# Strassen–Winograd weight sums of the three square projections precomputed to DRAM and streamed back through a three-buffer ring, with smaller statistics matmuls and engine rebalancing

A Trainium2 kernel in Tile, reviewed for correctness before it was run.

## The reference

~~~python
import math
import jax, jax.numpy as jnp
from jax import lax
import numpy as np
D_MODEL = 1024
BATCH = 1
SEQ = 1024
DEPTH = 1
DEC_BATCH = 1
DEC_SEQ = 64
PAST_LEN = 2048
CHUNK = 64
D_MIX = D_MODEL
D_SSM = D_MIX // 2
SSM_GROUP = 16
N_SSM_GROUPS = D_SSM // SSM_GROUP
SSM_STATE = 64
D_ATT = D_MIX - D_SSM
N_HEADS = 4
HEAD_DIM = D_ATT // (2 * N_HEADS)
V_DIM = 2 * HEAD_DIM
D_IN = D_SSM + 3 * D_ATT
N_MEM = 256
N_MEM_HEADS = 4
MEM_HEAD_DIM = D_MODEL // N_MEM_HEADS
D_FF = 2816
Q_BLOCK = 128
EPS = 1e-6
kernel_name = "hymba_s5_diffattn_streaming_step"
F32 = jnp.float32
def rmsnorm(x, g):
    xf = x.astype(F32)
    y = xf * lax.rsqrt(jnp.mean(xf * xf, axis=-1, keepdims=True) + EPS)
    return (y * g.astype(F32)).astype(x.dtype)
def swiglu(x, w_gu, w_d):
    gate, up = jnp.split(x @ w_gu, 2, axis=-1)
    return (jax.nn.silu(gate) * up) @ w_d
def ffn_half(x, g, w_gu, w_d):
    return x + 0.5 * swiglu(rmsnorm(x, g), w_gu, w_d)
def mix_inputs(h, g_mix, w_in):
    z = rmsnorm(h, g_mix) @ w_in
    bsz, L, _ = z.shape
    u = z[..., :D_SSM]
    q = z[..., D_SSM:D_SSM + D_ATT].reshape(bsz, L, N_HEADS, 2, HEAD_DIM)
    k = z[..., D_SSM + D_ATT:D_SSM + 2 * D_ATT].reshape(bsz, L, N_HEADS, 2 * HEAD_DIM)
    v = z[..., D_SSM + 2 * D_ATT:].reshape(bsz, L, N_HEADS, V_DIM)
    return u, q, k, v
def s5_mixer(u, h0_re, h0_im, a_re, a_im, log_dt, b_re, b_im, c_re, c_im, d_skip, w_glu, b_glu):
    bsz, L, _ = u.shape
    lam = lax.complex(a_re.astype(F32), a_im.astype(F32))
    dt = jnp.exp(log_dt.astype(F32))[:, None]
    a_bar = jnp.exp(lam * dt)
    b = lax.complex(b_re.astype(F32), b_im.astype(F32))
    b_bar = ((a_bar - 1.0) / lam)[..., None] * b
    ug = u.astype(F32).reshape(bsz, L, N_SSM_GROUPS, SSM_GROUP)
    bu = jnp.einsum('gph,blgh->blgp', b_bar, ug)
    h0 = lax.complex(h0_re.astype(F32), h0_im.astype(F32))
    bu = bu.at[:, 0].add(a_bar * h0)
    a_seq = jnp.broadcast_to(a_bar, bu.shape)
    def combine(left, right):
        a_l, b_l = left
        a_r, b_r = right
        return a_r * a_l, a_r * b_l + b_r
    _, hs = lax.associative_scan(combine, (a_seq, bu), axis=1)
    c = lax.complex(c_re.astype(F32), c_im.astype(F32))
    y = jnp.einsum('ghp,blgp->blgh', c, hs).real + d_skip.astype(F32).reshape(N_SSM_GROUPS, SSM_GROUP) * ug
    y = jax.nn.gelu(y.reshape(bsz, L, D_SSM))
    y = y * jax.nn.sigmoid(y @ w_glu.astype(F32) + b_glu.astype(F32))
    h_last = hs[:, -1]
    return y.astype(u.dtype), h_last.real, h_last.imag
def alibi_slopes():
    return 2.0 ** (-8.0 * jnp.arange(1, N_HEADS + 1, dtype=F32) / N_HEADS)
def diff_lambda(lq, lk, lam_init):
    lq = lq.astype(F32)
    lk = lk.astype(F32)
    return jnp.exp(jnp.sum(lq[0] * lk[0])) - jnp.exp(jnp.sum(lq[1] * lk[1])) + lam_init
def diff_attend(q, k, v, qpos, kpos, lam, mask):
    kk = k.reshape(k.shape[:3] + (2, HEAD_DIM))
    s = jnp.einsum('bqhme,bkhme->bhmqk', q.astype(F32), kk.astype(F32)) * (HEAD_DIM ** -0.5)
    dist = jnp.abs(qpos[:, None] - kpos[None, :]).astype(F32)
    s = s - alibi_slopes()[None, :, None, None, None] * dist
    if mask is not None:
        s = jnp.where(mask, s, -jnp.inf)
    p = jax.nn.softmax(s, axis=-1)
    w = p[:, :, 0] - lam * p[:, :, 1]
    return jnp.einsum('bhqk,bkhv->bqhv', w, v.astype(F32))
def subln(o, g_subln, lam_init):
    return rmsnorm(o, g_subln) * (1.0 - lam_init)
def diff_attn_prompt(q, k, v, lam, lam_init, g_subln):
    bsz, L = q.shape[:2]
    nblk = L // Q_BLOCK
    kpos = jnp.arange(L)
    qb = q.reshape(bsz, nblk, Q_BLOCK, N_HEADS, 2, HEAD_DIM).swapaxes(0, 1)
    def block(args):
        qi, i = args
        qpos = i * Q_BLOCK + jnp.arange(Q_BLOCK)
        mask = (kpos[None, :] // CHUNK) <= (qpos[:, None] // CHUNK)
        return diff_attend(qi, k, v, qpos, kpos, lam, mask)
    o = lax.map(block, (qb, jnp.arange(nblk)))
    o = o.swapaxes(0, 1).reshape(bsz, L, N_HEADS, V_DIM)
    return subln(o, g_subln, lam_init)
def diff_attn_sample(q, k_new, v_new, k_cache, v_cache, lam, lam_init, g_subln):
    past = k_cache.shape[1]
    n_new = q.shape[1]
    k_all = jnp.concatenate([k_cache, k_new.astype(k_cache.dtype)], axis=1)
    v_all = jnp.concatenate([v_cache, v_new.astype(v_cache.dtype)], axis=1)
    qpos = past + jnp.arange(n_new)
    kpos = jnp.arange(past + n_new)
    o = diff_attend(q, k_all, v_all, qpos, kpos, lam, None)
    return subln(o, g_subln, lam_init)
def merge_groups(y_ssm, y_att, w_out):
    bsz, L = y_ssm.shape[:2]
    cat = jnp.concatenate([y_ssm, y_att.reshape(bsz, L, D_ATT).astype(y_ssm.dtype)], axis=-1)
    return cat @ w_out
def mem_kv(mem, g_mem, w_ck, w_cv):
    bsz = mem.shape[0]
    m = rmsnorm(mem, g_mem)
    mk = (m @ w_ck).reshape(bsz, N_MEM, N_MEM_HEADS, MEM_HEAD_DIM)
    mv = (m @ w_cv).reshape(bsz, N_MEM, N_MEM_HEADS, MEM_HEAD_DIM)
    return mk, mv
def cross_attend(h, g_cross, w_cq, w_co, mk, mv):
    bsz, L, _ = h.shape
    q = (rmsnorm(h, g_cross) @ w_cq).reshape(bsz, L, N_MEM_HEADS, MEM_HEAD_DIM)
    s = jnp.einsum('bqhd,bkhd->bhqk', q.astype(F32), mk.astype(F32)) * (MEM_HEAD_DIM ** -0.5)
    p = jax.nn.softmax(s, axis=-1)
    o = jnp.einsum('bhqk,bkhd->bqhd', p, mv.astype(F32)).reshape(bsz, L, D_MODEL)
    return o.astype(h.dtype) @ w_co
def setup_inputs(seed: int = 0) -> dict:
    key = jax.random.key(seed)
    keys = iter(jax.random.split(key, 48))
    def nrm(shape, scale=1.0):
        return scale * jax.random.normal(next(keys), shape, F32)
    def gain(shape):
        return 1.0 + nrm(shape, 0.02)
    G, P, H = N_SSM_GROUPS, SSM_STATE, SSM_GROUP
    n_idx = jnp.arange(P, dtype=F32)
    inp = {}
    inp["x_prompt"] = nrm((BATCH, SEQ, D_MODEL))
    inp["x_sample"] = nrm((DEC_BATCH, DEC_SEQ, D_MODEL))
    inp["cache_attn_k"] = nrm((DEPTH, DEC_BATCH, PAST_LEN, N_HEADS, 2 * HEAD_DIM))
    inp["cache_attn_v"] = nrm((DEPTH, DEC_BATCH, PAST_LEN, N_HEADS, V_DIM))
    inp["state_s5_re"] = nrm((DEPTH, DEC_BATCH, G, P), 0.5)
    inp["state_s5_im"] = nrm((DEPTH, DEC_BATCH, G, P), 0.5)
    inp["cache_mem_k"] = nrm((DEPTH, DEC_BATCH, N_MEM, N_MEM_HEADS, MEM_HEAD_DIM))
    inp["cache_mem_v"] = nrm((DEPTH, DEC_BATCH, N_MEM, N_MEM_HEADS, MEM_HEAD_DIM))
    inp["mem_prompt"] = nrm((BATCH, N_MEM, D_MODEL))
    inp["g_ffn1"] = gain((DEPTH, D_MODEL))
    inp["w_ffn1_gu"] = nrm((DEPTH, D_MODEL, 2 * D_FF), D_MODEL ** -0.5)
    inp["w_ffn1_d"] = nrm((DEPTH, D_FF, D_MODEL), D_FF ** -0.5)
    inp["g_mix"] = gain((DEPTH, D_MODEL))
    inp["w_in"] = nrm((DEPTH, D_MODEL, D_IN), D_MODEL ** -0.5)
    inp["ssm_a_re"] = -0.5 + nrm((DEPTH, G, P), 0.01)
    inp["ssm_a_im"] = math.pi * n_idx + nrm((DEPTH, G, P), 0.01)
    inp["ssm_log_dt"] = jax.random.uniform(next(keys), (DEPTH, G), F32, math.log(1e-3), math.log(1e-1))
    inp["ssm_b_re"] = nrm((DEPTH, G, P, H), (2 * H) ** -0.5)
    inp["ssm_b_im"] = nrm((DEPTH, G, P, H), (2 * H) ** -0.5)
    inp["ssm_c_re"] = nrm((DEPTH, G, H, P), (2 * P) ** -0.5)
    inp["ssm_c_im"] = nrm((DEPTH, G, H, P), (2 * P) ** -0.5)
    inp["ssm_d"] = nrm((DEPTH, D_SSM))
    inp["w_glu"] = nrm((DEPTH, D_SSM, D_SSM), D_SSM ** -0.5)
    inp["b_glu"] = nrm((DEPTH, D_SSM), 0.01)
    inp["lambda_q"] = nrm((DEPTH, 2, HEAD_DIM), 0.1)
    inp["lambda_k"] = nrm((DEPTH, 2, HEAD_DIM), 0.1)
    inp["g_subln"] = gain((DEPTH, V_DIM))
    inp["w_out"] = nrm((DEPTH, D_MIX, D_MODEL), D_MIX ** -0.5)
    inp["g_mem"] = gain((DEPTH, D_MODEL))
    inp["g_cross"] = gain((DEPTH, D_MODEL))
    inp["w_cq"] = nrm((DEPTH, D_MODEL, D_MODEL), D_MODEL ** -0.5)
    inp["w_ck"] = nrm((DEPTH, D_MODEL, D_MODEL), D_MODEL ** -0.5)
    inp["w_cv"] = nrm((DEPTH, D_MODEL, D_MODEL), D_MODEL ** -0.5)
    inp["w_co"] = nrm((DEPTH, D_MODEL, D_MODEL), D_MODEL ** -0.5)
    inp["g_ffn2"] = gain((DEPTH, D_MODEL))
    inp["w_ffn2_gu"] = nrm((DEPTH, D_MODEL, 2 * D_FF), D_MODEL ** -0.5)
    inp["w_ffn2_d"] = nrm((DEPTH, D_FF, D_MODEL), D_FF ** -0.5)
    inp["g_final"] = gain((D_MODEL,))
    return inp
def reference(x_prompt, x_sample, cache_attn_k, cache_attn_v, state_s5_re, state_s5_im,
              cache_mem_k, cache_mem_v, mem_prompt,
              g_ffn1, w_ffn1_gu, w_ffn1_d, g_mix, w_in,
              ssm_a_re, ssm_a_im, ssm_log_dt, ssm_b_re, ssm_b_im, ssm_c_re, ssm_c_im, ssm_d,
              w_glu, b_glu, lambda_q, lambda_k, g_subln, w_out,
              g_mem, g_cross, w_cq, w_ck, w_cv, w_co,
              g_ffn2, w_ffn2_gu, w_ffn2_d, g_final):
    xp, xs = x_prompt, x_sample
    kp_l, vp_l, rep_l, imp_l, mkp_l, mvp_l = [], [], [], [], [], []
    ks_l, vs_l, res_l, ims_l = [], [], [], []
    for l in range(DEPTH):
        lam_init = 0.8 - 0.6 * math.exp(-0.3 * l)
        lam = diff_lambda(lambda_q[l], lambda_k[l], lam_init)
        ssm = (ssm_a_re[l], ssm_a_im[l], ssm_log_dt[l], ssm_b_re[l], ssm_b_im[l],
               ssm_c_re[l], ssm_c_im[l], ssm_d[l], w_glu[l], b_glu[l])
        hp = ffn_half(xp, g_ffn1[l], w_ffn1_gu[l], w_ffn1_d[l])
        up, qp, kp, vp = mix_inputs(hp, g_mix[l], w_in[l])
        zero_state = jnp.zeros((xp.shape[0], N_SSM_GROUPS, SSM_STATE), F32)
        yp_ssm, rep, imp = s5_mixer(up, zero_state, zero_state, *ssm)
        yp_att = diff_attn_prompt(qp, kp, vp, lam, lam_init, g_subln[l])
        hp = hp + merge_groups(yp_ssm, yp_att, w_out[l])
        mkp, mvp = mem_kv(mem_prompt, g_mem[l], w_ck[l], w_cv[l])
        hp = hp + cross_attend(hp, g_cross[l], w_cq[l], w_co[l], mkp, mvp)
        xp = ffn_half(hp, g_ffn2[l], w_ffn2_gu[l], w_ffn2_d[l])
        hs = ffn_half(xs, g_ffn1[l], w_ffn1_gu[l], w_ffn1_d[l])
        us, qs, ks, vs = mix_inputs(hs, g_mix[l], w_in[l])
        ys_ssm, res, ims = s5_mixer(us, state_s5_re[l], state_s5_im[l], *ssm)
        ys_att = diff_attn_sample(qs, ks, vs, cache_attn_k[l], cache_attn_v[l], lam, lam_init, g_subln[l])
        hs = hs + merge_groups(ys_ssm, ys_att, w_out[l])
        hs = hs + cross_attend(hs, g_cross[l], w_cq[l], w_co[l], cache_mem_k[l], cache_mem_v[l])
        xs = ffn_half(hs, g_ffn2[l], w_ffn2_gu[l], w_ffn2_d[l])
        kp_l.append(kp); vp_l.append(vp); rep_l.append(rep); imp_l.append(imp)
        mkp_l.append(mkp); mvp_l.append(mvp)
        ks_l.append(ks); vs_l.append(vs); res_l.append(res); ims_l.append(ims)
    y_prompt = rmsnorm(xp, g_final)
    y_sample = rmsnorm(xs, g_final)
    return (y_prompt, y_sample,
            jnp.stack(kp_l), jnp.stack(vp_l), jnp.stack(rep_l), jnp.stack(imp_l),
            jnp.stack(mkp_l), jnp.stack(mvp_l),
            jnp.stack(ks_l), jnp.stack(vs_l), jnp.stack(res_l), jnp.stack(ims_l))
_drawn_inputs = setup_inputs
def setup_inputs(seed=0):
    import zlib
    import numpy as np
    out = dict(_drawn_inputs(seed))
    spreads = {}
    factors = {'g_ffn1': 5.619,
     'g_mix': 2.85,
     'ssm_a_re': 53.102,
     'b_glu': 200.0,
     'g_subln': 33.839,
     'g_mem': 7.432,
     'g_cross': 36.69,
     'g_ffn2': 22.544,
     'g_final': 19.996,
     'cache_attn_k': 8.0,
     'cache_attn_v': 8.0,
     'ssm_c_re': 20.048,
     'ssm_c_im': 19.694}
    for name, (base, spread) in spreads.items():
        noise = np.random.default_rng([zlib.crc32(name.encode()), seed]).standard_normal(out[name].shape)
        drawn = base * np.exp(spread * noise) if base else spread * noise
        out[name] = __import__('jax').numpy.asarray(drawn.astype(out[name].dtype))
    for name, factor in factors.items():
        out[name] = (out[name] * factor).astype(out[name].dtype)
    return out
~~~

## The kernel before

This version passed the check below.

Parts that the change does not touch are left out, as marked.

~~~python
import math
from collections import deque
from itertools import chain, zip_longest
from contextlib import ExitStack, nullcontext
import concourse.bass as bass
import concourse.tile as tile
from concourse import mybir
from concourse._compat import with_exitstack
F32 = mybir.dt.float32
F32R = mybir.dt.float32r
I32 = mybir.dt.int32
AF = mybir.ActivationFunctionType
ALU = mybir.AluOpType
AX = mybir.AxisListType
P = 128
D = 1024
KT = D // P
NP = 1024
NS = 64
NT = NP + NS
CHS = ((0, 364), (364, 726), (726, 1088))
HT = NT // 2
DFF = 2816
NJ = DFF // P
EPS = 1e-6
LAM_INIT = 0.8 - 0.6 * math.exp(-0.3 * 0)
SLOPES = [2.0 ** (-8.0 * (i + 1) / 4) for i in range(4)]
TS = 8
NC = NT // TS
NCP = NP // TS
NPAIR = 16
S_CHS = ((0, 360), (360, 720), (720, 1088))
NROWS = 36
BIG = 3.0e38
Y_AT = (32, 33, 34, 35)
ORDER = (7, 6, 5, 4, 3, 2, 1, 0)
LAGS = (2, 4, 5)
HEAD_AT = 5
STREAM_AT = 1
LAST = ((0, 256), (256, 640), (640, 896), (896, 1088))
LAST_TILES = ((0, 1), (2, 3, 4), (5, 6), (7, 8))
X_AHEAD = 2
RS1_AT = 4, 7
X4_ACT = True
SQ_ACT = True, True, True, False, True
KEEP0 = 1
X_YIELD = ((4, 7), (1, 2, 3, 4, 5, 7))
ORDERED = False
SKEWS = 5, 4
H2_PAUSE = 3
H3_NAMES = "t1", "t2"
H3_YIELD = ("t1", 3), ("t2", 1)
H3_ORDERED = False
PREP_AT = 6
MEM_AT = 23
LOW_G = 1, 3
LOW_G3 = {"t3": (), "t4": (), "b22": ()}
LOW_G0 = {}
Q_AT = 4
C_LAG = 4
C_EARLY = 2
COMPUTE = {mybir.EngineType.PE, mybir.EngineType.Activation, mybir.EngineType.DVE, mybir.EngineType.Pool}
@with_exitstack
def tile_hymba_step(ctx: ExitStack, tc: tile.TileContext, a, o):
    nc = tc.nc
    rows = ctx.enter_context(tc.tile_pool(name="rows", bufs=NROWS))
    wp = ctx.enter_context(tc.tile_pool(name="wp", bufs=7))
    cp = ctx.enter_context(tc.tile_pool(name="cp", bufs=1))
    sp = ctx.enter_context(tc.tile_pool(name="sp", bufs=3))
    ps = ctx.enter_context(tc.tile_pool(name="ps", bufs=7, space=bass.MemoryType.PSUM))
    pr = ctx.enter_context(tc.tile_pool(name="pr", bufs=1, space=bass.MemoryType.PSUM))
    dr = ctx.enter_context(tc.tile_pool(name="dr", bufs=1, space=bass.MemoryType.DRAM))
    V, A, G, T = nc.vector, nc.scalar, nc.gpsimd, nc.tensor
    load = nc.sync.dma_start
    store = nc.sync.dma_start
    cnt = [0]
    def nm(s):
        cnt[0] += 1
        return f"{s}_{cnt[0]}"
    def row(shape=(P, NT), dt=F32):
        return rows.tile(list(shape), dt, tag="r", name=nm("r"))
    def bank():
        return ps.tile([P, 512], F32, tag="b", name=nm("b"))
    def small(shape, tag, dt=F32):
        return sp.tile(list(shape), dt, tag=tag, name=nm(tag), bufs=6 if tag in ("rr", "ss", "mn", "xr") else 3)
    def const(shape, name, dt=F32):
        return cp.tile(list(shape), dt, tag=name, name=name)
    def dram(shape, name):
        return dr.tile(list(shape), F32, tag=name, name=name)
    bg = deque()
    def pump(n=1):
        while n > 0 and bg:
            try:
                next(bg[0])
                n -= 1
            except StopIteration:
                bg.popleft()
    def pump_all():
        for g in list(bg):
            try:
                next(g)
            except StopIteration:
                bg.remove(g)
    ident = const([P, P], "ident")
    load(out=ident, in_=a["c_ident"])
    ones = const([P, P], "ones")
    V.memset(ones, 1.0)
    A.activation(const([P, 1], "warm"), ones[:, 0:1], AF.Sqrt)
    def tr(out, in_):
        n = in_.shape[0]
        T.transpose(out, in_, ident[:n, :n])
    def half(shape=(P, 512), dt=F32):
        return wp.tile(list(shape), dt, tag="ws", name=nm("ws"), bufs=4)
    def w_raw(src):
        raw = wp.tile([P, 4, P], F32, tag="wr", name=nm("wr"), bufs=4)
        load(out=raw, in_=src)
        return raw
    def split_into(hi, lo, x):
        r = pr.tile(list(x.shape), F32R, tag="q", name=nm("q"))
        A.copy(hi, x)
        A.copy(r, x)
        V.tensor_tensor(out=lo, in0=x, in1=r.bitcast(F32), op=ALU.subtract)
    def w_split(raw):
        hi = wp.tile([P, 4, P], F32R, tag="wh", name=nm("wh"))
        lo = wp.tile([P, 4, P], F32R, tag="wl", name=nm("wl"))
        split_into(hi, lo, raw)
        return hi, lo
    def load_w(src):
        parts = [w_split(w_raw(src[:, k:k + 4])) for k in range(0, src.shape[1], 4)]
        return [(hi[:, k], lo[:, k]) for hi, lo in parts for k in range(4)]
    def mm3(p, items, n, chs, first=0):
        for i, (wh, wl, xh, xl) in enumerate(items):
            for q, (w, x) in enumerate(((wh, xh), (wh, xl), (wl, xh))):
                for pc, (c0, c1) in zip(p, chs):
                    T.matmul(pc[:, :c1 - c0], w, x[:, c0:c1],
                             start=(first + i == 0 and q == 0), stop=(first + i == n - 1 and q == 2))
    def units(wsrcs, xs, mid=None, at=None, chs=CHS):
        n = len(xs)
        ws = [load_w(src) for src in wsrcs]
        ps_ = [[bank() for _ in range(3)] for _ in ws]
        for k0, k1 in ((0, at or n), (at or n, n)):
            for w, p in zip(ws, ps_):
                mm3(p, ((*w[k], *xs[k]) for k in range(k0, k1)), n, chs, k0)
            if mid and k0 == 0:
# ... lines 145 to 150 left out
    def times(p, rb):
# ... lines 152 to 154 left out
        return z
    def split(src, gcol=None):
        hi, lo = row(src.shape, F32R), row(src.shape, F32R)
        if gcol is None:
            A.copy(hi, src)
            V.tensor_tensor(out=lo, in0=src, in1=hi.bitcast(F32), op=ALU.subtract)
        else:
            A.activation(hi, src, AF.Copy, scale=gcol)
            V.scalar_tensor_tensor(out=lo, in0=src, scalar=gcol, in1=hi.bitcast(F32),
                                   op0=ALU.mult, op1=ALU.subtract)
        return hi, lo
    def rsqrt_mean(ssq, n, shape, tag, table=True):
        v, h, y, t = (small(shape, tag + s) for s in "vhyt")
        V.tensor_scalar(out=v, in0=ssq, scalar1=1.0 / n, scalar2=EPS, op0=ALU.mult, op1=ALU.add)
        if table:
            A.activation(t, v, AF.Sqrt)
# ... lines 171 to 181 left out
    def token_bcast(rst):
        rb = row()
        for b, (t0, t1) in enumerate(((0, 4), (4, 8), (8, 9))):
            p = bank()
            for t in range(t0, t1):
# ... lines 187 to 191 left out
    class Stats:
        def __init__(self):
            self.acc = None
        def add(self, h):
# ... lines 196 to 229 left out
    TH = (slice(0, HT), slice(HT, NT))
    T1, T2 = TH
    HTILES = ((0, P), (P, P), (2 * P, P), (3 * P, P), (4 * P, HT - 4 * P))
    def half_rstd(ssq, rb, c):
        rst = rsqrt_mean(ssq, D, [P, 5], "rh")
        yield
# ... lines 236 to 241 left out
    class Operands:
        def __init__(self, need, low_g={}):
            self.need, self.low_g, self.made, self.t = need, low_g, {}, [None] * 4
        def value(self, name, k):
# ... lines 246 to 260 left out
            else:
                a0, a1, o_ = x(4 + k, 0)[:, T1], t[:, T2], T2
            V.tensor_tensor(out=t[:, o_], in0=a0, in1=a1, op=ALU.subtract)
            return t[:, o_]
        def high(self, name, k):
# ... lines 266 to 268 left out
        def low(self, name, k, r, v):
            eng = G if k in self.low_g.get(name, LOW_G) else V
            eng.tensor_tensor(out=r[:, 1], in0=v, in1=r[:, 0].bitcast(F32), op=ALU.subtract)
            self.made[name, k] = r
        def get(self, name, k):
# ... lines 274 to 277 left out
    HW = HT // 2
    HC = ((0, HW), (HW, HT))
    def parts(p, t):
        return [(p[c][:, :HW], t[:, c * HW:(c + 1) * HW]) for c in range(2)]
    class Held:
        def __init__(self):
            self.made, self.turn = {}, [0, 0]
        def __call__(self, name, i, make):
            if (name, i) not in self.made:
                self.made[name, i] = make()
            return self.made[name, i]
        def split_w(self, w):
            n = self.turn[0] % 7
            hi, lo = (self(t, n, lambda: wp.tile([P, 512], F32R, tag=t, name=nm(t))) for t in ("wh", "wl"))
            self.turn[0] += 1
            split_into(hi, lo, w)
            return hi, lo
    class Block:
        def __init__(self, held, n, w_src, u=None, u_src=None, swap=False):
            self.swap = swap
            self.held, self.n, self.w_src, self.u_src = held, n, w_src, u_src
            self.u, self.x, self.w = u or [None] * (2 * n), {}, {}
            self.a11, self.a12, self.a21, self.a22, self.s1 = ([None] * n for _ in range(5))
        def load(self, part, k):
            n, held = self.n, self.held
            if k >= n:
                return
            j = k + (n if part > 1 else 0)
            wj = self.w_src(j)
            if part % 2 == 0:
                u = self.u[j] = held("u", k + 2 * part, row)
                load(out=u, in_=self.u_src(j))
            elif part == 1:
                self.a11[k] = held("a11", k, lambda: wp.tile([P, 512], F32, tag="wr", name=nm("wr"), bufs=4))
                self.a21[k] = held("a21", k // 2, lambda: row([P, 2, 512]))[:, k % 2]
                halves = (wj[:, 512:1024], wj[:, 0:512]) if self.swap else (wj[:, 0:512], wj[:, 512:1024])
                load(out=self.a11[k], in_=halves[0])
                load(out=self.a21[k], in_=halves[1])
            else:
                both = held("both", k, lambda: row([P, 2, 512]))
                self.a12[k], self.a22[k] = both[:, 0], both[:, 1]
                if self.swap:
                    for c in range(2):
                        load(out=both[:, c], in_=wj[:, 512 - 512 * c:1024 - 512 * c])
                else:
                    load(out=both, in_=wj.rearrange("p (c m) -> p c m", c=2))
        def value(self, q, k, late):
            lo_, hi_ = self.u[k], self.u[self.n + k]
            if q in (0, 1, 6):
                return (lo_[:, T1], hi_[:, T1])[q] if q < 2 else hi_[:, T2]
            if q == 3 and late:
                V.tensor_tensor(out=lo_[:, T1], in0=lo_[:, T2], in1=lo_[:, T1], op=ALU.subtract)
            x, y, o_ = {2: (hi_[:, T2] if late else lo_[:, T2], lo_[:, T1], lo_[:, T1]),
                        3: (hi_[:, T2], lo_[:, T1], lo_[:, T1]),
                        4: (hi_[:, T2], lo_[:, T2], lo_[:, T2]), 5: (hi_[:, T1], lo_[:, T1], hi_[:, T1])}[q]
            V.tensor_tensor(out=o_, in0=x, in1=y, op=ALU.subtract)
            return o_
        def mix(self, k):
            a11, a21, a22 = self.a11[k], self.a21[k], self.a22[k]
            s1 = self.s1[k] = self.held("s1", k, lambda: half([P, 512]))
            G.tensor_tensor(out=s1, in0=a21, in1=a22, op=ALU.add)
            G.tensor_tensor(out=a21, in0=a11, in1=a21, op=ALU.subtract)
            G.tensor_tensor(out=a11, in0=a22, in1=a21, op=ALU.subtract)
        def prepare(self, q, k, late=False):
            held = self.held
            if k == 0:
                held.turn[1] += 1
            if k >= self.n:
                return
            if self.s1[k] is None and q:
                self.mix(k)
            w = (self.a11[k], self.a12[k], self.s1[k], self.a11[k], self.a21[k], self.a22[k], self.a12[k])[q]
            self.w[q, k] = held.split_w(w)
            if q == 1:
                G.tensor_tensor(out=w, in0=w, in1=self.a11[k], op=ALU.subtract)
            v, r = self.value(q, k, late), held("x", 4 * (held.turn[1] % 2) + k, lambda: row([P, 2, HT], F32R))
            A.copy(r[:, 0], v)
            V.tensor_tensor(out=r[:, 1], in0=v, in1=r[:, 0].bitcast(F32), op=ALU.subtract)
            self.x[q, k] = r
        def product(self, q, i):
            p = [bank(), bank()]
            items = []
            for k in range(self.n):
                (wh, wl), r = self.w[q, k], self.x[q, k]
                items.append((wh[:, i * P:(i + 1) * P], wl[:, i * P:(i + 1) * P], r[:, 0], r[:, 1]))
            mm3(p, items, self.n, HC)
            return p
    TURNS = (0, 1, 3, 4, 5, 2, 6)
    DONE = {1: (0, 0), 5: (4, 0), 2: (4, 1), 6: (0, 1)}
    def square(d, outs, done, step=lambda n, i: None, src_d=None):
        def place(q, i):
            t, c = {1: (outs[i], 1), 5: (d.u[i], 1), 2: (d.u[i], 0), 6: (d.u[4 + i], 0)}[q]
            return t[:, TH[c]]
        def fetch(q, i):
            m, c = DONE[q]
            if src_d is not None:
                load(out=place(q, i), in_=src_d[m + i, :, TH[c]])
        def residual(q, i):
            if src_d is not None and q in DONE:
                m, c = DONE[q]
                x = outs[m + i][:, TH[c]]
                (V if q == 1 else G).tensor_tensor(out=x, in0=x, in1=place(q, i), op=ALU.add)
        for n, q in enumerate(TURNS):
            for i in range(4):
# ... lines 382 to 386 left out
                if q == 0:
                    for pc, oc_ in parts(p, c22):
                        A.copy(oc_, pc)
                else:
                    for o_, x_ in {1: ((c11, c22),), 3: ((c12, c22),), 4: ((c21, c12),), 5: ((c21, c21),),
                                   2: ((c22, c22), (c12, c12)), 6: ((c12, c12),)}[q]:
                        for (pc, oc_), (_, xc) in zip(parts(p, o_), parts(p, x_)):
                            V.tensor_tensor(out=oc_, in0=pc, in1=xc, op=ALU.add)
                if q == 4:
                    A.copy(c22, c21)
                if q in DONE:
                    if q == 1:
                        residual(q, i)
                    done(DONE[q][0] + i, DONE[q][1])
                step(n, i)
                if n < 6:
                    d.prepare(TURNS[n + 1], i, True)
                if n in (0, 2, 3, 4):
                    fetch((1, None, 5, 6, 2)[n], i)
    class Normed:
        def __init__(self, rows_, g):
            self.rows, self.g, self.begun, self.made, self.acc, self.rb = rows_, g, set(), set(), None, None
            self.sq, self.turn = None, 0
        def add(self, k, c):
            if self.acc is None:
                self.acc = row([P, 2, HT])
            x = self.rows[k][:, TH[c]]
            if c not in self.begun:
                self.begun.add(c)
                A.activation(self.acc[:, c], x, AF.Square)
            else:
                if self.sq is None:
                    self.sq = row([P, 2, HT])
                t = self.sq[:, self.turn]
                self.turn = 1 - self.turn
                A.activation(t, x, AF.Square)
                G.tensor_tensor(out=self.acc[:, c], in0=self.acc[:, c], in1=t, op=ALU.add)
        def finish(self, c):
            ssq = small([P, 5], "hq")
            V.memset(ssq, 1.0)
            p, q = bank(), bank()
            for t, (t0, n) in enumerate(HTILES):
                T.matmul((p if t < 4 else q)[:n, (t % 4) * P:(t % 4 + 1) * P], self.acc[:, c, t0:t0 + n], ones,
                         start=True, stop=True)
            V.tensor_copy(ssq[:, 0:4], p.rearrange("p (t n) -> p t n", n=P)[:, :, 0])
            n = HT - 512
            V.tensor_copy(ssq[:n, 4:5], q[:n, 0:1])
            if self.rb is None:
                self.rb = row()
            yield from half_rstd(ssq, self.rb, c)
        def get(self, k, c):
            if (k, c) not in self.made:
                self.made.add((k, c))
                x = self.rows[k][:, TH[c]]
                A.activation(x, x, AF.Copy, scale=self.g[k])
            return self.rows[k]
        def by_tile(self):
            ssq, acc = small([P, 9], "ssq"), self.acc.rearrange("p c n -> p (c n)")
            V.memset(ssq, 1.0)
            for t0, t1 in ((0, 4), (4, 8), (8, 9)):
                p = bank()
                for t in range(t0, t1):
                    n = P if t < 8 else NS
                    T.matmul(p[:n, (t - t0) * P:(t - t0 + 1) * P], acc[:, t * P:t * P + n], ones, start=True, stop=True)
                n = P if t0 < 8 else NS
                V.tensor_copy(ssq[:n, t0:t1], p.rearrange("p (t n) -> p t n", n=P)[:n, 0:t1 - t0, 0])
            return rsqrt_mean(ssq, D, [P, 9], "rs")
    def ffn(ops, w_gu, w_d, src_d, rb, between, side=iter(()), ordered=False, on_row=None, on_chunk=None):
        wg = w_gu.rearrange("(k p) m -> p k m", p=P)
        def prod(w, name):
# ... lines 457 to 465 left out
        def out(p, t):
            for pc, tc_ in parts(p, t):
                A.copy(tc_, pc)
        def add(p, t, to=None):
            for (pc, tc_), (_, oc) in zip(parts(p, t), parts(p, t if to is None else to)):
                V.tensor_tensor(out=oc, in0=pc, in1=tc_, op=ALU.add)
        def in_rows(n):
            ts = [row([P, 2, 4, P]) for _ in range((n + 1) // 2)]
            return [ts[i // 2][:, i % 2] for i in range(n)]
        def raws(j, spare):
            a1, a2 = wg[:, :, j * P:(j + 1) * P], wg[:, :, DFF + j * P:DFF + (j + 1) * P]
            srcs = a1[:, 0:4], a1[:, 4:8], a2[:, 0:4], a2[:, 4:8]
            if not spare:
                return [w_raw(x) for x in srcs]
            r = in_rows(4)
            for t, x in zip(r, srcs):
                load(out=t, in_=x)
            return r
        def mixed(r, spare):
            s1, s2, s4 = in_rows(3) if spare else [half([P, 4, P]) for _ in range(3)]
            G.tensor_tensor(out=s1, in0=r[2], in1=r[3], op=ALU.add)
            G.tensor_tensor(out=s2, in0=s1, in1=r[0], op=ALU.subtract)
            G.tensor_tensor(out=r[2], in0=r[0], in1=r[2], op=ALU.subtract)
            G.tensor_tensor(out=s4, in0=r[1], in1=s2, op=ALU.subtract)
# ... lines 490 to 534 left out
        rest = range(20, NJ)
        def prepare(j):
            r = raws(j, j == 1)
            nxt.append((r, mixed(r, j == 1)))
# ... lines 539 to 875 left out
    def s5_prep(f):
        misc, rk, bw, w1 = prep
        pows = misc[:, 0:256].rearrange("p (q n j) -> p q n j", q=2, n=8)
        def part(c0, *shape):
            n = math.prod(shape[1:])
            names = [f"d{i}" for i in range(len(shape) - 1)]
# ... lines 882 to 986 left out
    s_fin = const([P, 2, 2, NPAIR], "s_fin")
    def three(dst, src):
        for b, n in ((0, 3), (1, 3), (2, 2)):
            A.copy(dst[:, 3 * b:3 * b + n].rearrange("p g n -> p (g n)"), src[b][:, :n * NC])
# ... lines 991 to 1085 left out
    st1 = Stats()
    h1_d, xs = dram([KT, P, NT], "h1_d"), []
    def mix_row(m, h):
        xs.append(split(h, g_mix[m]))
        st1.add(h)
        store(out=h1_d[m], in_=h)
    ffn(ops0, a["w_ffn1_gu"][0], a["w_ffn1_d"][0], h0_d, None, x_start(), chain(s5_params(), diff_lambda(), *(s5_prep(f) for f in range(4))), ORDERED, on_row=mix_row)
    pump(1000)
    wi = a["w_in"][0].rearrange("(k p) m -> p k m", p=P)
    rb = [None]
    def in_unit(c, by_step=False):
        chs = S_CHS if by_step else CHS
        p = unit(wi[:, :, c * P:(c + 1) * P], xs, pump_all, chs)
# ... lines 1099 to 1108 left out
    def to_tokens(z, zp, zs, out_p, out_s, hd):
# ... lines 1110 to 1116 left out
        V.tensor_copy(zs, p[:NS, :P])
        store(out=o[out_p][0, 0, :, hd].rearrange("(t p) e -> p t e", p=P), in_=zp)
        store(out=o[out_s][0, 0, :, hd], in_=zs)
        yield
    wide_row = row([P, 768])
# ... lines 1122 to 1125 left out
    def wide_powers():
        pr_, t, u = (wide_row[:, c:c + n].rearrange("p (i j) -> p i j", j=NPAIR) for c, n in ((512, 128), (640, 64), (704, 64)))
        G.tensor_copy(pr_[:, 0], pw_[0][:, 7])
        G.tensor_copy(wide[1][:, 0], api[:, 7])
        v = pr_, wide[1]
        for n in (1, 2, 4):
            x, y = [z[:, 0:n] for z in v], [z[:, n - 1:n].to_broadcast([P, n, NPAIR]) for z in v]
            for q, op in enumerate((ALU.subtract, ALU.add)):
                G.tensor_tensor(out=t[:, :n], in0=x[0], in1=y[q], op=ALU.mult)
                G.tensor_tensor(out=u[:, :n], in0=x[1], in1=y[1 - q], op=ALU.mult)
                G.tensor_tensor(out=v[q][:, n:2 * n], in0=t[:, :n], in1=u[:, :n], op=op)
        for q in range(2):
            G.tensor_copy(wide[0][:, :, :, q], pr_.rearrange("p i (f j) -> p i f j", f=4))
        G.tensor_scalar(out=wide[2], in0=wide[1], scalar1=-1.0, scalar2=None, op0=ALU.mult)
    wide_powers()
    for f in range(4):
        u = in_unit(f, True)
        pump_all()
        bg.append(s5_main(f, u))
    kT, qT, vt, vsr = [], [], [], row([NS, 4, P])
    for hd in range(4):
        k = in_unit(8 + hd)
        pump_all()
        kT.append(k)
        bg.append(to_tokens(k, row([P, 8, P]), row([NS, P]), "new_attn_k_prompt", "attn_k_sample", hd))
        qT.append(in_unit(4 + hd))
        pump_all()
        v = in_unit(12 + hd)
        pump_all()
        vt.append(row([P, 8, P]))
        bg.append(to_tokens(v, vt[hd], vsr[:, hd], "new_attn_v_prompt", "attn_v_sample", hd))
    pump(1000)
    s5_final_states()
    cat = [None] * 8
    id2 = const([P, 64], "id2")
    V.tensor_tensor(out=id2, in0=ident[:, 0:64], in1=ident[:, 64:128], op=ALU.add)
    class Head:
        pass
    def head_start(hd):
# ... lines 1165 to 1167 left out
        for m in range(2):
            lo_, hi_ = slice(64 * (1 - m), 64 * (1 - m) + 64), slice(64 * m, 64 * m + 64)
            A.copy(s.ks[m][hi_], s.k[hi_, :NP])
            G.tensor_tensor(out=s.ks[m][lo_], in0=s.k[hi_, :NP], in1=s.ks[m][hi_].bitcast(F32), op=ALU.subtract)
        s.bias = row([P, NP])
        load(out=s.bias, in_=a["c_bias_p"][hd])
        s.oh, s.hx = row([P, 8, P]), row([P, 4, P])
        s.ssq = small([P, 9], "ssq")
        s.qs = [None] * 4
        V.memset(s.ssq, 1.0)
        return s
    def q_stack(s, i):
# ... lines 1180 to 1182 left out
        for m in range(2):
            lo_, hi_ = slice(64 * (1 - m), 64 * (1 - m) + 64), slice(64 * m, 64 * m + 64)
            A.copy(qs[hi_, m, 0], s.q[hi_, c])
            G.tensor_copy(qs[lo_, m, 0], s.q[hi_, c])
            G.tensor_tensor(out=qs[hi_, m, 1], in0=s.q[hi_, c], in1=qs[hi_, m, 0].bitcast(F32), op=ALU.subtract)
            G.memset(qs[lo_, m, 1].bitcast(F32), 0.0)
    class Item:
        pass
    def scores(s, i):
# ... lines 1192 to 1196 left out
        for m in range(2):
            w = row([P, NP])
            for j, (c0, c1) in enumerate(cut):
                p = bank()
                for r in range(2):
# ... lines 1202 to 1335 left out
    def mem_norm():
# ... lines 1337 to 1353 left out
        for k in range(KT):
            p = bank()
            for t in range(2):
                tr(p[:, t * P:(t + 1) * P], mrow[t][:, k * P:(k + 1) * P])
            hi, lo = mh[k // 4][:, k % 4], ml[k // 4][:, k % 4]
            A.activation(hi, p[:, :256], AF.Copy, scale=g_mem[k])
            V.scalar_tensor_tensor(out=lo, in0=p[:, :256], scalar=g_mem[k], in1=hi.bitcast(F32),
                                   op0=ALU.mult, op1=ALU.subtract)
            if k % 4 == 3:
                yield
# ... lines 1364 to 1366 left out
    for f in range(4):
# ... lines 1368 to 1375 left out
        V.tensor_tensor(out=z.rearrange("p (c s) -> p s c", s=TS), in0=s.rearrange("p (s c) -> p s c", s=TS),
                        in1=yT[f], op=ALU.mult)
        store(out=y_d[f], in_=z)
    seq = [(hd, i) for hd in range(4) for i in ORDER]
    def q_ready(n):
# ... lines 1381 to 1384 left out
    for n in range(32 + LAGS[2] + 1):
        if n < 32:
            if n % 8 == STREAM_AT:
                bg.append(stream(heads[n // 8]))
            items.append(scores(heads[n // 8], seq[n][1]))
            if n % 8 == HEAD_AT and n < 24:
# ... lines 1391 to 1393 left out
        if n == MEM_AT:
            bg.append(mem_norm())
        if n in Y_AT:
            y = row()
            load(out=y, in_=y_d[Y_AT.index(n)])
            cat[Y_AT.index(n)] = y
        if 0 <= n - LAGS[1] < 32:
            transposes(items[n - LAGS[1]])
        if 0 <= n - LAGS[0] < 32:
            combine(items[n - LAGS[0]])
        pump_all()
        if 0 <= n - LAGS[2] < 32:
            m = n - LAGS[2]
            values(items[m])
            items[m] = None
            if m % 8 == 7:
                bg.append(subln(heads[m // 8]))
    def weights_of(w):
        return lambda k: w[k * P:(k + 1) * P]
    def begin(d):
        for k in range(4):
            d.load(1, k)
        for k in range(4):
            d.prepare(0, k)
        for k in range(4):
            d.load(3, k)
    h2_d = dram([KT, P, NT], "h2_d")
    h2 = [row() for _ in range(KT)]
    norm2 = Normed(h2, g_cross)
    def mem_proj(w, name):
        wv = w.rearrange("(k p) m -> p k m", p=P)
        feat, tok = [row([P, 4, 256]) for _ in range(2)], [row([P, D]) for _ in range(2)]
        for b in range(2):
            for u in range(4):
                c = 4 * b + u
                wk = load_w(wv[:, :, c * P:(c + 1) * P])
                p = bank()
                for k in range(KT):
                    hi, lo = mh[k // 4][:, k % 4], ml[k // 4][:, k % 4]
                    wh, wl = wk[k]
                    for q, (w_, x_) in enumerate(((wh, hi), (wh, lo), (wl, hi))):
                        T.matmul(p[:, :256], w_, x_, start=(k == 0 and q == 0), stop=(k == KT - 1 and q == 2))
                A.copy(feat[b][:, u], p[:, :256])
                pump()
            for t in range(2):
                p = bank()
                for u in range(4):
                    tr(p[:, u * P:(u + 1) * P], feat[b][:, u, t * P:(t + 1) * P])
                V.tensor_copy(tok[t][:, 512 * b:512 * b + 512], p)
        for t in range(2):
            store(out=o[name][0, 0, t * P:(t + 1) * P].rearrange("p h e -> p (h e)"), in_=tok[t])
        return feat, tok
    rs2 = []
    def h2_norm():
        yield from steps(H2_PAUSE)
        for k in range(4):
            norm2.get(k, 1)
            yield
        r = norm2.by_tile()
        V.tensor_scalar(out=r, in0=r, scalar1=1.0 / 16, scalar2=None, op0=ALU.mult)
        rs2.append(r)
    mv_d = dram([2, P, D], "mv_d")
    _, mv = mem_proj(a["w_cv"][0], "mem_v_prompt")
    for t in range(2):
        store(out=mv_d[t], in_=mv[t])
    d = Block(Held(), 4, weights_of(a["w_out"][0]), cat)
    begin(d)
    pump(1000)
    def h2_done(m, c):
        store(out=h2_d[m, :, TH[c]], in_=h2[m][:, TH[c]])
        norm2.add(m, c)
    def out_step(n, i):
        if n in (2, 5, 6):
            m, c = DONE[TURNS[{2: 1, 5: 4, 6: 5}[n]]]
            norm2.get(m + i, c)
    square(d, h2, h2_done, out_step, h1_d)
    bg.append(h2_norm())
    mkT, _ = mem_proj(a["w_ck"][0], "mem_k_prompt")
    pump(1000)
# ... lines 1473 to 1475 left out
    def cache_prep():
# ... lines 1477 to 1481 left out
        for c in range(0, KT, 2):
# ... lines 1483 to 1489 left out
            yield
        for n, kf in enumerate((mkT, ksT)):
            for t in range(2):
                keys[n][t] = split(kf[t])
                yield
        for t in range(2):
            cv[t] = row([P, D])
            load(out=cv[t], in_=a["cache_mem_v"][0, 0, t * P:(t + 1) * P].rearrange("p h e -> p (h e)"))
    oc = [None] * KT
    queries = [None] * KT
    def q_split(hd):
# ... lines 1501 to 1503 left out
    def c_scores(hd, i):
# ... lines 1505 to 1515 left out
        if i % 2 == 0:
            ch["pe"] = half([P, 2, 256])
        pe = ch["pe"][:, i % 2]
        A.activation(pe[:n], p[:n, :256], AF.Exp, bias=mx[:n], scale=rs, accum_out=ss[:n])
        V.reciprocal(r[:n], ss[:n])
        return hd, i, pe, r, n
    q = deque()
    def cq_step(n, i):
        if n > 3:
            pump()
        if n == 6:
            if i == 0:
                pump(1000)
                q_split(0)
            if i > 3 - C_EARLY:
                q.append(c_scores(0, i - 4 + C_EARLY))
    bg.append(cache_prep())
    d = Block(Held(), 4, weights_of(a["w_cq"][0]), h2, swap=True)
    begin(d)
    square(d, cq[4:] + cq[:4], lambda m, c: None, cq_step)
    pump(1000)
    mvs = []
    for t in range(2):
        x = row([P, D])
        load(out=x, in_=mv_d[t])
        mvs.append(split(x))
    def c_values(hd, i, pe, r, n):
        V.tensor_scalar(out=pe[:n], in0=pe[:n], scalar1=r[:n], scalar2=None, op0=ALU.mult)
        if "pT" not in ch:
            ch["pT"] = [(row([P, NP], F32R), row([P, NP], F32R)) for _ in range(2)]
# ... lines 1546 to 1548 left out
        if i < 8:
            for t in range(2):
                tr(ch["p"][t][:, (i % 4) * P:(i % 4 + 1) * P], pe[:, t * P:(t + 1) * P])
            if i % 4 == 3:
                for t in range(2):
                    hi, lo = (x[:, (i // 4) * 512:(i // 4 + 1) * 512] for x in pT[t])
                    A.copy(hi, ch["p"][t])
                    V.tensor_tensor(out=lo, in0=ch["p"][t], in1=hi.bitcast(F32), op=ALU.subtract)
            return
        p = bank()
        for t in range(2):
            tr(p[:, t * NS:(t + 1) * NS], pe[:NS, t * P:(t + 1) * P])
        pts = half([P, 2, NS])
        A.copy(pts.rearrange("p t m -> p (t m)"), p[:, :2 * NS])
        for d in range(2):
            c = 2 * hd + d
            pb = [bank(), bank()]
            mm3(pb, [(mvs[t][0][:, c * P:(c + 1) * P], mvs[t][1][:, c * P:(c + 1) * P], pT[t][0], pT[t][1])
                     for t in range(2)], 2, ((0, 512), (512, 1024)))
            oc[c] = row()
            for b in range(2):
                A.copy(oc[c][:, 512 * b:512 * b + 512], pb[b])
        p = bank()
        for t in range(2):
            T.matmul(p[:NS, :256], pts[:, t], cv[t][:, 256 * hd:256 * hd + 256], start=(t == 0), stop=(t == 1))
        osx = half([NS, 256])
        A.copy(osx, p[:NS, :256])
        ch["osx"] = (hd, osx)
    def c_tail(hd, osx):
# ... lines 1578 to 1580 left out
        for d in range(2):
            V.tensor_copy(oc[2 * hd + d][:, NP:NT], p[:, d * NS:(d + 1) * NS])
    for hd in range(4):
        for i in range(9):
            if hd or i >= C_EARLY:
                q.append(c_scores(hd, i))
            if i == Q_AT and hd < 3:
                q_split(hd + 1)
            if "osx" in ch and i == 4:
                c_tail(*ch.pop("osx"))
            if len(q) > C_LAG:
                c_values(*q.popleft())
    while q:
        c_values(*q.popleft())
    d = Block(Held(), 4, weights_of(a["w_co"][0]), oc)
    begin(d)
    h3_d, h3 = dram([KT, P, NT], "h3_d"), [row() for _ in range(KT)]
    norm3 = Normed(h3, g_ffn2)
    ops3 = Operands(norm3.get, LOW_G3)
    c_tail(*ch.pop("osx"))
    def h3_done(m, c):
        store(out=h3_d[m, :, TH[c]], in_=h3[m][:, TH[c]])
        norm3.add(m, c)
    n0 = norm3.finish(0)
    def co_step(n, i):
        if (n, i) == (6, 0):
            next(n0)
# ... lines 1608 to 1612 left out
    gf = []
    def final_tiles(ts, h3):
        nt = len(ts)
        ss, pbs = small([P, 2 * nt], "fss"), []
        V.memset(ss, 1.0)
        for i, t in enumerate(ts):
            n = P if t < 8 else NS
            pb, sq = [bank(), bank()], row([P, D])
# ... lines 1621 to 1627 left out
        r = rsqrt_mean(ss[:, 0:nt], D, [P, nt], "rf%d" % nt)
        for i, (t, n, pb) in enumerate(pbs):
            y, yo = row([P, D]), o["y_prompt"][0, t * P:(t + 1) * P] if t < 8 else o["y_sample"][0]
            for b in range(2):
                c = slice(512 * b, 512 * b + 512)
                V.scalar_tensor_tensor(out=y[:n, c], in0=pb[b][:n], scalar=r[:n, i:i + 1], in1=gf[0][:n, c],
                                       op0=ALU.mult, op1=ALU.mult)
                store(out=yo[:, c], in_=y[:n, c])
        yield
    def final_chunk(c, h3, held):
        if c == 0:
            gf.append(held("a21", 1, row).rearrange("p c n -> p (c n)"))
            load(out=gf[0], in_=a["g_final"].unsqueeze(0).to_broadcast([P, D]))
        last = c == len(LAST) - 1
        for ts in [LAST_TILES[c]] if last else [(t,) for t in LAST_TILES[c]]:
            bg.append(final_tiles(ts, h3))
    for k in range(KT):
        oc[k] = None
    def h_start():
        n1 = norm3.finish(1)
# ... lines 1648 to 1677 left out
_INS = ['x_prompt', 'x_sample', 'cache_attn_k', 'cache_attn_v', 'state_s5_re', 'state_s5_im', 'cache_mem_k',
# ... lines 1679 to 1682 left out
_OUTS = [('y_prompt', (1, 1024, 1024)), ('y_sample', (1, 64, 1024)),
# ... lines 1684 to 1688 left out
def kernel(**inputs):
# ... lines 1690 to 1695 left out
    a = {n: nc.dram_tensor(n, v.shape, mybir.dt.from_np(v.dtype), kind="ExternalInput").ap()
         for n, v in arrays.items()}
    o = {n: nc.dram_tensor("o_" + n, s, F32, kind="ExternalOutput").ap() for n, s in _OUTS}
# ... lines 1699 to 1703 left out
~~~

## The change

The three 1024×1024 projections (`w_out`, `w_cq`, `w_co`) use a seven-product Winograd scheme whose weight combinations were formed on GpSimd inside the product loop. The new `weight_sums` generator forms them earlier, in the background of the input projection, and stores them in `sums_d`. `SquareBlock` then only fetches each turn's ready weight, three turns ahead, into rotating buffers. Smaller edits move the `low` subtractions to the Vector engine, drop the PSUM staging copy in `mem_proj`, and compute half-row statistics with four-column matmuls in one bank.

~~~diff
--- before.py
+++ after.py
@@ -28,8 +28,9 @@
 TS = 8
 NC = NT // TS
 NCP = NP // TS
 NPAIR = 16
+SUMS_AT = 2
 S_CHS = ((0, 360), (360, 720), (720, 1088))
 NROWS = 36
 BIG = 3.0e38
 Y_AT = (32, 33, 34, 35)
@@ -52,9 +53,9 @@
 H3_YIELD = ("t1", 3), ("t2", 1)
 H3_ORDERED = False
 PREP_AT = 6
 MEM_AT = 23
-LOW_G = 1, 3
+LOW_G = ()
 LOW_G3 = {"t3": (), "t4": (), "b22": ()}
 LOW_G0 = {}
 Q_AT = 4
 C_LAG = 4
@@ -119,15 +120,19 @@
         r = pr.tile(list(x.shape), F32R, tag="q", name=nm("q"))
         A.copy(hi, x)
         A.copy(r, x)
         V.tensor_tensor(out=lo, in0=x, in1=r.bitcast(F32), op=ALU.subtract)
-    def w_split(raw):
+    def w_split(raw, staged=True):
         hi = wp.tile([P, 4, P], F32R, tag="wh", name=nm("wh"))
         lo = wp.tile([P, 4, P], F32R, tag="wl", name=nm("wl"))
-        split_into(hi, lo, raw)
+        if staged:
+            split_into(hi, lo, raw)
+        else:
+            A.copy(hi, raw)
+            V.tensor_tensor(out=lo, in0=raw, in1=hi.bitcast(F32), op=ALU.subtract)
         return hi, lo
-    def load_w(src):
-        parts = [w_split(w_raw(src[:, k:k + 4])) for k in range(0, src.shape[1], 4)]
+    def load_w(src, staged=True):
+        parts = [w_split(w_raw(src[:, k:k + 4]), staged) for k in range(0, src.shape[1], 4)]
         return [(hi[:, k], lo[:, k]) for hi, lo in parts for k in range(4)]
     def mm3(p, items, n, chs, first=0):
         for i, (wh, wl, xh, xl) in enumerate(items):
             for q, (w, x) in enumerate(((wh, xh), (wh, xl), (wl, xh))):
@@ -309,19 +314,14 @@
                 load(out=u, in_=self.u_src(j))
             elif part == 1:
                 self.a11[k] = held("a11", k, lambda: wp.tile([P, 512], F32, tag="wr", name=nm("wr"), bufs=4))
                 self.a21[k] = held("a21", k // 2, lambda: row([P, 2, 512]))[:, k % 2]
-                halves = (wj[:, 512:1024], wj[:, 0:512]) if self.swap else (wj[:, 0:512], wj[:, 512:1024])
-                load(out=self.a11[k], in_=halves[0])
-                load(out=self.a21[k], in_=halves[1])
+                load(out=self.a11[k], in_=wj[:, 0:512])
+                load(out=self.a21[k], in_=wj[:, 512:1024])
             else:
                 both = held("both", k, lambda: row([P, 2, 512]))
                 self.a12[k], self.a22[k] = both[:, 0], both[:, 1]
-                if self.swap:
-                    for c in range(2):
-                        load(out=both[:, c], in_=wj[:, 512 - 512 * c:1024 - 512 * c])
-                else:
-                    load(out=both, in_=wj.rearrange("p (c m) -> p c m", c=2))
+                load(out=both, in_=wj.rearrange("p (c m) -> p c m", c=2))
         def value(self, q, k, late):
             lo_, hi_ = self.u[k], self.u[self.n + k]
             if q in (0, 1, 6):
                 return (lo_[:, T1], hi_[:, T1])[q] if q < 2 else hi_[:, T2]
@@ -349,8 +349,11 @@
             w = (self.a11[k], self.a12[k], self.s1[k], self.a11[k], self.a21[k], self.a22[k], self.a12[k])[q]
             self.w[q, k] = held.split_w(w)
             if q == 1:
                 G.tensor_tensor(out=w, in0=w, in1=self.a11[k], op=ALU.subtract)
+            self.operand(q, k, late)
+        def operand(self, q, k, late):
+            held = self.held
             v, r = self.value(q, k, late), held("x", 4 * (held.turn[1] % 2) + k, lambda: row([P, 2, HT], F32R))
             A.copy(r[:, 0], v)
             V.tensor_tensor(out=r[:, 1], in0=v, in1=r[:, 0].bitcast(F32), op=ALU.subtract)
             self.x[q, k] = r
@@ -361,8 +364,51 @@
                 (wh, wl), r = self.w[q, k], self.x[q, k]
                 items.append((wh[:, i * P:(i + 1) * P], wl[:, i * P:(i + 1) * P], r[:, 0], r[:, 1]))
             mm3(p, items, self.n, HC)
             return p
+    sums_d = dram([3, 4, 4, P, 4, P], "sums_d")
+    def weight_sums(n, w, swap=False):
+        i11, i21, i12, i22 = (1, 0, 3, 2) if swap else (0, 1, 2, 3)
+        for k in range(4):
+            ts = [half([P, 4, P]) for _ in range(4)]
+            for c, t in enumerate(ts):
+                for h in range(2):
+                    wj = w[(4 * h + k) * P:(4 * h + k + 1) * P].rearrange("p (h c n) -> p h c n", h=2, c=4)
+                    load(out=t[:, 2 * h:2 * h + 2], in_=wj[:, :, c])
+            yield
+            for c, t in enumerate(ts):
+                a11, a21, a12, a22 = (t[:, i] for i in (i11, i21, i12, i22))
+                G.tensor_tensor(out=a22, in0=a21, in1=a22, op=ALU.add)
+                G.tensor_tensor(out=a21, in0=a11, in1=a21, op=ALU.subtract)
+                G.tensor_tensor(out=a11, in0=a22, in1=a11, op=ALU.subtract)
+                G.tensor_tensor(out=a12, in0=a12, in1=a11, op=ALU.subtract)
+                store(out=sums_d[n, k, c], in_=t)
+    class SquareBlock(Block):
+        def __init__(self, number, w, u, swap=False):
+            super().__init__(Held(), 4, None, u, swap=swap)
+            self.number, self.wd, self.raw = number, w, {}
+        def fetch(self, n, k):
+            if n >= 7:
+                return
+            q, g = TURNS[n], n % 3
+            if g < 2:
+                t = self.held("wr" if g else "ws", k, (lambda: wp.tile([P, 512], F32, tag="wr", name=nm("wr"), bufs=4))
+                              if g else lambda: half([P, 512]))
+            else:
+                t = self.held("w2", k // 2, lambda: row([P, 2, 512]))[:, k % 2]
+            if q in (0, 1, 5):
+                j, h = (k if q == 0 else 4 + k), (q == 5) != self.swap
+                load(out=t, in_=self.wd[j * P:(j + 1) * P, 512 * h:512 * h + 512])
+            else:
+                i = {2: 3, 3: 0, 4: 1, 6: 2}[q] ^ self.swap
+                load(out=t.rearrange("p (c n) -> p c n", c=4),
+                     in_=sums_d[self.number, k, :, :, i].rearrange("c p n -> p c n"))
+            self.raw[q, k] = t
+        def prepare(self, q, k, late=False):
+            if k == 0:
+                self.held.turn[1] += 1
+            self.w[q, k] = self.held.split_w(self.raw[q, k])
+            self.operand(q, k, late)
     TURNS = (0, 1, 3, 4, 5, 2, 6)
     DONE = {1: (0, 0), 5: (4, 0), 2: (4, 1), 6: (0, 1)}
     def square(d, outs, done, step=lambda n, i: None, src_d=None):
         def place(q, i):
@@ -400,8 +446,9 @@
                     done(DONE[q][0] + i, DONE[q][1])
                 step(n, i)
                 if n < 6:
                     d.prepare(TURNS[n + 1], i, True)
+                d.fetch(n + 3, i)
                 if n in (0, 2, 3, 4):
                     fetch((1, None, 5, 6, 2)[n], i)
     class Normed:
         def __init__(self, rows_, g):
@@ -423,15 +470,14 @@
                 G.tensor_tensor(out=self.acc[:, c], in0=self.acc[:, c], in1=t, op=ALU.add)
         def finish(self, c):
             ssq = small([P, 5], "hq")
             V.memset(ssq, 1.0)
-            p, q = bank(), bank()
+            p = bank()
             for t, (t0, n) in enumerate(HTILES):
-                T.matmul((p if t < 4 else q)[:n, (t % 4) * P:(t % 4 + 1) * P], self.acc[:, c, t0:t0 + n], ones,
-                         start=True, stop=True)
-            V.tensor_copy(ssq[:, 0:4], p.rearrange("p (t n) -> p t n", n=P)[:, :, 0])
+                T.matmul(p[:n, 4 * t:4 * t + 4], self.acc[:, c, t0:t0 + n], ones[:, 0:4], start=True, stop=True)
             n = HT - 512
-            V.tensor_copy(ssq[:n, 4:5], q[:n, 0:1])
+            V.tensor_copy(ssq[:, 0:4], p[:, 0:16].rearrange("p (t n) -> p t n", n=4)[:, :, 0])
+            V.tensor_copy(ssq[:n, 4:5], p[:n, 16:17])
             if self.rb is None:
                 self.rb = row()
             yield from half_rstd(ssq, self.rb, c)
         def get(self, k, c):
@@ -1137,14 +1183,17 @@
         for q in range(2):
             G.tensor_copy(wide[0][:, :, :, q], pr_.rearrange("p i (f j) -> p i f j", f=4))
         G.tensor_scalar(out=wide[2], in0=wide[1], scalar1=-1.0, scalar2=None, op0=ALU.mult)
     wide_powers()
+    bg.append(weight_sums(0, a["w_out"][0]))
     for f in range(4):
         u = in_unit(f, True)
         pump_all()
         bg.append(s5_main(f, u))
     kT, qT, vt, vsr = [], [], [], row([NS, 4, P])
     for hd in range(4):
+        if hd == SUMS_AT:
+            bg.append(chain(weight_sums(2, a["w_co"][0]), weight_sums(1, a["w_cq"][0], True)))
         k = in_unit(8 + hd)
         pump_all()
         kT.append(k)
         bg.append(to_tokens(k, row([P, 8, P]), row([NS, P]), "new_attn_k_prompt", "attn_k_sample", hd))
@@ -1407,17 +1456,15 @@
             values(items[m])
             items[m] = None
             if m % 8 == 7:
                 bg.append(subln(heads[m // 8]))
-    def weights_of(w):
-        return lambda k: w[k * P:(k + 1) * P]
     def begin(d):
-        for k in range(4):
-            d.load(1, k)
-        for k in range(4):
-            d.prepare(0, k)
-        for k in range(4):
-            d.load(3, k)
+        for n in range(3):
+            for k in range(4):
+                d.fetch(n, k)
+            if n == 0:
+                for k in range(4):
+                    d.prepare(0, k)
     h2_d = dram([KT, P, NT], "h2_d")
     h2 = [row() for _ in range(KT)]
     norm2 = Normed(h2, g_cross)
     def mem_proj(w, name):
@@ -1425,9 +1472,9 @@
         feat, tok = [row([P, 4, 256]) for _ in range(2)], [row([P, D]) for _ in range(2)]
         for b in range(2):
             for u in range(4):
                 c = 4 * b + u
-                wk = load_w(wv[:, :, c * P:(c + 1) * P])
+                wk = load_w(wv[:, :, c * P:(c + 1) * P], False)
                 p = bank()
                 for k in range(KT):
                     hi, lo = mh[k // 4][:, k % 4], ml[k // 4][:, k % 4]
                     wh, wl = wk[k]
@@ -1455,9 +1502,9 @@
     mv_d = dram([2, P, D], "mv_d")
     _, mv = mem_proj(a["w_cv"][0], "mem_v_prompt")
     for t in range(2):
         store(out=mv_d[t], in_=mv[t])
-    d = Block(Held(), 4, weights_of(a["w_out"][0]), cat)
+    d = SquareBlock(0, a["w_out"][0], cat)
     begin(d)
     pump(1000)
     def h2_done(m, c):
         store(out=h2_d[m, :, TH[c]], in_=h2[m][:, TH[c]])
@@ -1529,9 +1576,9 @@
                 q_split(0)
             if i > 3 - C_EARLY:
                 q.append(c_scores(0, i - 4 + C_EARLY))
     bg.append(cache_prep())
-    d = Block(Held(), 4, weights_of(a["w_cq"][0]), h2, swap=True)
+    d = SquareBlock(1, a["w_cq"][0], h2, swap=True)
     begin(d)
     square(d, cq[4:] + cq[:4], lambda m, c: None, cq_step)
     pump(1000)
     mvs = []
@@ -1591,9 +1638,9 @@
             if len(q) > C_LAG:
                 c_values(*q.popleft())
     while q:
         c_values(*q.popleft())
-    d = Block(Held(), 4, weights_of(a["w_co"][0]), oc)
+    d = SquareBlock(2, a["w_co"][0], oc)
     begin(d)
     h3_d, h3 = dram([KT, P, NT], "h3_d"), [row() for _ in range(KT)]
     norm3 = Normed(h3, g_ffn2)
     ops3 = Operands(norm3.get, LOW_G3)
~~~

## The check

The check is the build for the chip, then a run in the instruction-level simulator with its race detector on. The run must end, and the outputs must be finite and agree with the reference within bounds. The ways it can end:

A. it passes
B. a data race: two accesses to the same memory (SBUF, PSUM or DRAM) that nothing orders, a PSUM bank conflict among them
C. a semaphore race: a wait that different increments can meet, or an increment or clear that is not ordered with a wait and can change what the wait sees
D. deadlock or hang: instructions wait on each other for ever, whether the build finds the cycle, the simulator stops, or the run times out
E. NaN or inf turns up in an output or on the way
F. wrong values: finite, but they differ from the reference by more than the check allows
G. a read of memory that was never written or still holds another tile's data, or an access out of bounds
H. the build refuses the kernel: no space, an operand or instruction that the hardware rules do not allow, or a check of the builder such as low-precision accumulation
I. the chip stops the program with an error

## The review, before the run

**Algebra of the sums.** The old `mix` gave s1=a21+a22, s3=a11−a21, s2=a22−s3, and later s4=a12−s2. The new code writes s1 over a22, s3 over a21, s2=s1−a11 over a11, and s4=a12−s2 over a12. No operand is overwritten before its last use, and only the rounding of s2 differs.

**Indices.** `t[:, 2*h:2*h+2]` from row block `4*h+k` puts a11, a21, a12, a22 at 0..3. With `swap` they sit at 1, 0, 3, 2, which matches both `(1, 0, 3, 2)` and the `^ self.swap` in `fetch`.
- q=2, 3, 4, 6 read slots 3, 0, 1, 2, which hold s1, s2, s3, s4.
- q=0, 1, 5 read a11, a12, a22 directly. `h = (q == 5) != self.swap` picks the old column half in all six cases.
- The load view `"c p n -> p c n"` agrees with the store `sums_d[n, k, c]`, and all four planes are written for every n, k, c.

**Ring of raw weights.** Turn n uses buffer n%3: `ws` for 0, 3, 6; `wr` for 1, 4; `w2` for 2, 5. `d.fetch(n + 3, i)` refills the buffer of turn n, which was split at step n−1, or in `begin` for turn 0. The `raw` key is always set before `prepare` reads it: turns 0–2 in `begin`, turns 3–6 at n=0–3. Turns 7 and up return early. Tile orders the refill against the earlier reads.

**DRAM ordering.** Stores and loads of `sums_d` share the sync queue. By the Trainium skill's "DMA: Bandwidth & Descriptors", a shared queue alone does not order a load after a store. `sums_d` is a tracked DRAM tile like `h2_d`, so Tile supplies the wait. The sums generators yield four times each. The chain starts at `hd == SUMS_AT` and sees about twelve `pump_all` calls for eight yields, and `pump(1000)` follows. Every store is therefore traced before the first fetch.

**Slots of tag `ws` (four).** This place deserves the least trust.
- `weight_sums` takes all four per k. It depends on nothing else, and the next k waits only for its stores.
- A block now holds four `ws` tiles from `begin` until the n=5 `prepare`. The old `s1` tiles lived from n=0 to n=4.
- In block 1, `pe = half(...)` first appears at n=6, after the last read.
- In block 2, `begin(d)` precedes the final `c_tail(*ch.pop("osx"))`, and `osx` holds one slot. The fourth load waits for `c_tail`'s transposes. Those need only `osx`, `ident` and a bank, not anything from `begin`, so no cycle forms.
- In block 0, `pump(1000)` runs after `begin`. The tail of `subln` that sets `cat[7]` cannot still be pending at `begin`, since `d.prepare(0, 3)` evaluates `hi_[:, T1]` on `cat[7]` while tracing. `subln`, `cache_prep` and `s5_main` are partly hidden. A `half` inside `cache_prep` at n=4 would be dangerous through bank order. The visible bodies use `row` tiles, so this is a residual risk.

**Other slots.** `w2` takes two rows where `a21` plus `both` took six, so `rows` pressure falls. `wr` still needs four, and its last read is at n=3, before the next `load_w`. The `wh`/`wl` rotation and the `x` parity are unchanged.

**`finish`.** Five fp32 matmuls write columns 0–19 of one bank, each a complete group. The skill's "PSUM — Partial Sum Buffer" says a starting matmul clears status bits over the bank and quadrants, not data, so the earlier columns survive. The old code and `by_tile` rely on the same property. The reads cover columns 0, 4, 8, 12 on 128 partitions and column 16 on 32 partitions, all written.

**Smaller items found safe.**
- Unstaged `w_split` is the same arithmetic as `split`.
- `LOW_G = ()` only changes the engine.
- `Block.operand` is a pure extraction.
- Every visible `square` call now gets a `SquareBlock`, so `d.fetch` exists.
- The removed `weights_of` has no visible user left.

Chances: A 80%, B 2%, C 1%, D 8%, E 1%, F 3%, G 2%, H 3%, I 0%.

Forecast: A

## The result

The version passed the check. It also gave the right result on a Trainium2 chip.

## Which parts matter

Each of these was run through the same check:

- the change without its part at lines 427 to 1141 (from `p, q = bank(), bank()`) of the kernel before: produced NaN or inf ("NonfiniteError: sums_d_96 has 65536 nan elements, 100%")

## Why

**The precomputed sums have a producer, traced before every consumer.** `weight_sums` stores into `sums_d[n, k, c]`, and `SquareBlock.fetch` later loads `sums_d[self.number, k, :, :, i]`. `weight_sums(0, ...)` is appended before `for f in range(4):`. Those four trips hold at least four outer `pump_all()` calls, plus the `pump_all` that `in_unit` passes to `unit` as a callback. At `hd == SUMS_AT` the other two generators are chained. About twelve pumps remain there for eight yields, which need nine resumptions because the last stores follow the last yield, and `pump(1000)` follows the loop. The stores are therefore recorded first, and Tile can make each load wait for them because `sums_d` is a DRAM tile. The sync queue alone would not order the two, since the Trainium skill's "DMA: Bandwidth & Descriptors" says that sharing a queue does not.

The run with a part left out shows that this producer is needed. By the hunk headers, lines 427 to 1141 take in the `finish` edit and the line `bg.append(weight_sums(0, a["w_out"][0]))`. Without them the check reported "sums_d_96 has 65536 nan elements, 100%". One fetched operand has 4·128·128 = 65536 elements. That fits a load of plane `sums_d[0, k, :, :, i]` that nothing had written. The old `finish` cannot be the cause, since the version before passed with it.

**The sums are the right ones.** In `weight_sums` each overwrite comes after the last use of the old value: a22 becomes s1, a21 becomes s3, a11 becomes s2, a12 becomes s4. In slot order 0 to 3 the unswapped tile then holds s2, s3, s4, s1. The map `{2: 3, 3: 0, 4: 1, 6: 2}` picks s1, s2, s3, s4 for q = 2, 3, 4, 6, as the old tuple did after `mix` and the `q == 1` subtraction in the old `prepare`. Computing a11 before a21, or dropping `^ self.swap`, would give finite but wrong products (not run).

**The ring is refilled only after its reads.** Within one trip of `square`, `d.prepare(TURNS[n + 1], i, True)` reads the buffer of turn n + 1, and `d.fetch(n + 3, i)` refills a different one. The refilled buffer belongs to turn n, which was split one step earlier or in `begin`. Tile orders the reload against that split.

**The `ws` slots in block 2.** Four slots exist. `osx` is written first and holds one. The four loads of `begin(d)` come next in code, so the fourth waits for `osx` to be released. The release comes from `c_tail(*ch.pop("osx"))`, later in code. Nothing visible in `begin` takes a `bank()`, so the bank of `c_tail` is not behind a product that needs the fourth load. If `c_tail` stood after `square`, its bank would come in code order behind banks of products that need that load, and the wait would close into a cycle (not run).

**Statistics in one bank.** The matmuls of `finish` write columns `4 * t:4 * t + 4`, each a complete group. "PSUM — Partial Sum Buffer" says a starting matmul clears bits, not data, so earlier columns survive. The last tile covers 32 partitions, and only `p[:n, 16:17]` is read for it.

**Not settled.** No run isolates the `finish` edit, the engine move through `LOW_G`, the unstaged `w_split` or the ring depth. Uses of `half` in the omitted lines are covered only by the pass itself.

## On a chip

The store-to-load order through `sums_d` depends on DMA completion waits, because the skill's "DMA: Bandwidth & Descriptors" says a common queue does not order dependent transfers. The check ran with its race detector on and reported no unordered accesses. The version also gave the right result on a Trainium2 chip, but no count of runs is shown.

## The review in hindsight

The forecast of A was right. The step that decided it was the pump count, ending in "Every store is therefore traced before the first fetch." The run with a part left out shows that the producer is needed: with part of the change removed, a whole fetched operand of `sums_d` was NaN. It does not test the count itself.

The index table for q = 2, 3, 4, 6 and the reading of `osx` against the fourth load of block 2 also hold up against the code.

The 8% kept for deadlock rested on `half` uses in omitted lines, which the visible code could not close. The step on the ring of raw weights also holds: it names the earlier split of turn n, one step before or in `begin`, that the refill has to follow.

## What to carry to other kernels

When values formed in place move to a DRAM scratch filled by a background generator, count its yields plus one against the pumps, since work after the last yield needs one more resumption, and confirm that a draining call stands before the first load. A missing producer showed up here as a fully NaN scratch operand, and its element count matched one fetched operand. A shared DMA queue does not order a load after a store, so check that the scratch is a tile whose accesses are tracked.
